# A change to a kernel

A Trainium2 kernel in raw Bass. Each change is traced through the code before it is run; then its result is given, and at the end why.

## The inputs

From the reference program:

~~~python
D_MODEL = 1024
BATCH = 1
SEQ = 256
DEPTH = 1
HEAD_DIM = 64
MOBA_HEADS = 4
MOBA_BLOCK = 256
MOBA_TOPK = 3
MOBA_Q_CHUNK = 32
FOX_HEADS = 4
ATTN_Q_BLOCK = 128
CONV_CH = 256
CONV_K = 31
MLA_HEADS = 4
MLA_Q_LORA = 256
MLA_KV_LORA = 128
MLA_NOPE = 64
MLA_ROPE = 32
MLA_V = 64
ROPE_THETA = 10000.0
BRANCH_W = 256
N_BRANCH = 4
N_GROUPS = 4
EXPERTS_PER_GROUP = 8
N_EXPERTS = N_GROUPS * EXPERTS_PER_GROUP
TOPK_IN_GROUP = 2
EXPERT_FF = 256
MOE_ROW_BLOCK = 128
NORM_EPS = 1e-6
NEG_INF = -1e30
MOBA_W = MOBA_HEADS * HEAD_DIM
FOX_W = FOX_HEADS * HEAD_DIM
IN_COLS = 3 * MOBA_W + 3 * FOX_W + FOX_HEADS + 2 * CONV_CH + MLA_Q_LORA + MLA_KV_LORA + MLA_ROPE
kernel_name = "hybrid_moba_fox_conv_mla_hmoe"
_drawn_inputs = setup_inputs
def setup_inputs(seed: int = 0) -> dict:
    key = jax.random.key(seed)
    ks = jax.random.split(key, 26)
    f32 = jnp.float32
    nrm = lambda k, shape, sc: jax.random.normal(k, shape, f32) * sc
    L = DEPTH
    return {
        "x": nrm(ks[0], (BATCH, SEQ, D_MODEL), 1.0),
        "norm1_g": 1.0 + nrm(ks[1], (L, D_MODEL), 0.02),
        "w_in": nrm(ks[2], (L, D_MODEL, IN_COLS), D_MODEL ** -0.5),
        "b_forget": 4.0 + nrm(ks[3], (L, FOX_HEADS), 0.5),
        "conv_w": nrm(ks[4], (L, CONV_K, CONV_CH), CONV_K ** -0.5),
        "conv_b": nrm(ks[5], (L, CONV_CH), 0.02),
        "conv_ln_g": 1.0 + nrm(ks[6], (L, CONV_CH), 0.02),
        "conv_ln_b": nrm(ks[7], (L, CONV_CH), 0.02),
        "mla_gq": 1.0 + nrm(ks[8], (L, MLA_Q_LORA), 0.02),
        "mla_wuq": nrm(ks[9], (L, MLA_Q_LORA, MLA_HEADS * (MLA_NOPE + MLA_ROPE)), MLA_Q_LORA ** -0.5),
        "mla_gkv": 1.0 + nrm(ks[10], (L, MLA_KV_LORA), 0.02),
        "mla_wukv": nrm(ks[11], (L, MLA_KV_LORA, MLA_HEADS * (MLA_NOPE + MLA_V)), MLA_KV_LORA ** -0.5),
        "w_gate": nrm(ks[12], (L, N_BRANCH, D_MODEL, D_MODEL), D_MODEL ** -0.5),
        "b_gate": nrm(ks[13], (L, N_BRANCH, D_MODEL), 0.02),
        "w_branch": nrm(ks[14], (L, N_BRANCH, BRANCH_W, D_MODEL), BRANCH_W ** -0.5),
        "w_out": nrm(ks[15], (L, D_MODEL, D_MODEL), D_MODEL ** -0.5),
        "norm2_g": 1.0 + nrm(ks[16], (L, D_MODEL), 0.02),
        "w_router_group": nrm(ks[17], (L, D_MODEL, N_GROUPS), D_MODEL ** -0.5),
        "b_router_group": nrm(ks[18], (L, N_GROUPS), 0.01),
        "w_router_expert": nrm(ks[19], (L, D_MODEL, N_EXPERTS), D_MODEL ** -0.5),
        "b_router_expert": nrm(ks[20], (L, N_EXPERTS), 0.01),
        "w_exp_gate": nrm(ks[21], (L, N_EXPERTS, D_MODEL, EXPERT_FF), D_MODEL ** -0.5),
        "w_exp_up": nrm(ks[22], (L, N_EXPERTS, D_MODEL, EXPERT_FF), D_MODEL ** -0.5),
        "w_exp_down": nrm(ks[23], (L, N_EXPERTS, EXPERT_FF, D_MODEL), EXPERT_FF ** -0.5),
        "final_g": 1.0 + nrm(ks[24], (D_MODEL,), 0.02),
    }
def setup_inputs(seed=0):
    import zlib
    import numpy as np
    out = dict(_drawn_inputs(seed))
    spreads = {}
    factors = {'conv_ln_b': 15.98,
     'mla_gq': 3.167,
     'mla_gkv': 4.641,
     'b_gate': 3.142,
     'b_router_group': 14.304,
     'b_router_expert': 27.202,
     'final_g': 23.252,
     'b_forget': 24.696,
     'conv_b': 5.073,
     'conv_ln_g': 8.0,
     'norm2_g': 4.47}
    for name, (base, spread) in spreads.items():
        noise = np.random.default_rng([zlib.crc32(name.encode()), seed]).standard_normal(out[name].shape)
        drawn = base * np.exp(spread * noise) if base else spread * noise
        out[name] = __import__('jax').numpy.asarray(drawn.astype(out[name].dtype))
    for name, factor in factors.items():
        out[name] = (out[name] * factor).astype(out[name].dtype)
    return out
~~~

## The kernel

This version passes the check below. Parts that the changes do not touch are left out, as marked.

~~~python
from contextlib import ExitStack
import numpy as np
import concourse.bass as bass
from concourse import mybir
F32 = mybir.dt.float32
F32R = mybir.dt.float32r
I32 = mybir.dt.int32
ALU = mybir.AluOpType
ACT = mybir.ActivationFunctionType
AXX = mybir.AxisListType.X
P = 128
D = 1024
T = 256
TT = T // P
KD = D // P
# ... lines 16 to 47 left out
W_IN_UNITS = [("cq", 2052, 2308), ("ckv", 2308, 2468), ("fox_v", 1280, 1540), ("fox_q", 768, 1024),
# ... lines 49 to 51 left out
NIN = len(W_IN_UNITS)
# ... lines 53 to 58 left out
FIRST_SCORES = 6
# ... lines 60 to 97 left out
def after(engine, semaphore, value):
    if not isinstance(value, int) or value > 0:
        engine.wait_ge(semaphore, value)
def trunk_kernel(nc, A, out):
    ctx = ExitStack()
    with ctx:
        placed = {}
        def sb(name, shape, dt=F32):
            tensor = ctx.enter_context(nc.sbuf_tensor(name, shape, dt))
            placed[name] = nc.sbuf_base - 4 * int(np.prod(shape[1:]))
            return tensor
        def alias(name, of, at, n, dt):
            return nc.alloc_sbuf_tensor_at(name, [P, n], dt, offset=placed[of] + 4 * at)[:, :]
        names = """params_in ident_in tables_in norm_in wmla_in bias_in router_in
            sumsq xroot xscaled params_ps params_sb half_params xt_ps first_half x_hi x_split
            w_hi w_lo part_done proj_evac branch_ps
# ... lines 114 to 116 left out
            wrot_ready zeros_ready consts_ready mla_ps mla_evac rope_mul
            fox_f fox_exp fox_ln fox_ready fox_ps cum_ready
            score_ps conv_a_sb logit_ready row_max neg_max prob_exp prob_ready pt_ps pt_sb pv_ps attn_ready
            branch_w_hi branch_w_lo branch_x_hi branch_x_lo gate_t merged tmp_mul merge_hi merge_split
            tile_done h_ready wr_ready h_sq h_root h_rstd hs_hi hs_split hst_ps hst_sb_act dve_copies logits_ps router_exp router_tables
            rank_ps total_ps counts_sb sel_ready gather_ps xe_ready key_ready columns_ps places_ready rows_ps order_ready over_ready
            wselt_ps selt_sb hid_ps gate_ps hid_t hid_ready hidt_ps hidt_sb y_ps y_hi y_split o_ps
            last_first_half last_quarter last_ps half_added diagonal_ready final_g_ps final_g_ready final_sq final_root final_rstd first_half_out
            redone out_ready stored router_chain sel_part sel_chain step_chain x_chain acc_ready order_chain wsel_part
            slot_weight wsel_ready over_moved warm""".split()
# ... lines 127 to 131 left out
        EX = sb("expert_slots", [P, 12 * SLOT])
# ... lines 133 to 136 left out
            return EX[:, mixer_area + at:mixer_area + at + n]
        RAW = [area(i * RAWW, 8 * 260) for i in range(NRAW)]
        BRAW = [area(NRAW * RAWW + i * BRW, BRW) for i in range(NRAW)]
        kb_at = NRAW * (RAWW + BRW)
        KB = {b: area(kb_at + i * 1024, 1024).rearrange("p (h t) -> p h t", h=HEADS) for i, b in enumerate((3, 1, 0))}
        KPE = area(kb_at + 3072, 1024).rearrange("p (h t) -> p h t", h=HEADS)
        VMLA = area(kb_at + 4096, 512).rearrange("p (t c) -> p t c", t=TT)
        MH = alias("merged_hi", "expert_slots", mixer_area + 4 * SLOT, KD * T, F32R)
        XH = sb("act_hi", [P, KD * T], F32R)
        XL = sb("act_lo", [P, KD * T], F32R)
        WHL = sb("w_parts", [P, 2, NPART * PARTW], F32R)
        WH, WL = WHL[:, 0, :], WHL[:, 1, :]
        H = sb("residual", [P, TT, D])
        M = sb("merged_t", [P, KD * T])
        ML = alias("merged_lo", "merged_t", 0, KD * T, F32R)
        SEL = sb("select", [P, TT, STEP_SLOTS], F32R)
        SELT = sb("select_t", [P, 2, T], F32R)
        TABS = sb("shape_tables", [P, NKEEP])
        VEC = sb("vectors", [P, 258])
        SCR_N = 8516 + NTAB - NKEEP
        SCR = sb("scratch", [P, SCR_N])
# ... lines 158 to 195 left out
        UPAD = mx(2 * 286).rearrange("p (j t) -> p j t", j=2)
        CQV = mx(512)
        CQ = CQV.rearrange("p (j t) -> p j t", j=2)
        VM = CQV.rearrange("p (t c) -> p t c", t=TT)
# ... lines 200 to 210 left out
        VMAP = {3: VMLA, 1: VF, 0: VM}
# ... lines 212 to 224 left out
        OUT_ORDER = ((0, 0), (0, 1), (1, 0), (1, 1))
# ... lines 226 to 266 left out
        G2 = vv(KD)
# ... lines 268 to 279 left out
        WARM = vv(2)
# ... lines 281 to 298 left out
        bank = [ctx.enter_context(nc.psum_tensor(f"bank{i}", [P, 512], F32)) for i in range(8)]
        PA, PB, BRB, S0, S1, PT, PV, MISC = bank
        OUT = (S0, S1, PT, PV)
# ... lines 302 to 336 left out
        def part(w, q, cols=slice(0, 1024)):
            at = (q % NPART) * PARTW
            return w[:, at + cols.start:at + cols.stop]
# ... lines 340 to 403 left out
        def _(sp):
            for t in range(TT):
                sp.dma_start(H[:, t, :], x_v[:, t, :]).then_inc(x_tile_in[t], 16)
            def load_unit(n):
                if n >= NRAW:
                    sp.wait_ge(s.w_lo, 2 * (n - NRAW) + 2)
                dst, src = unit_dma(n)
                if n:
                    sp.dma_start(dst, src).then_inc(raw_in[n % NRAW], 16)
                else:
                    sp.dma_start(dst[:, :, 0:P], src[:, :, 0:P]).then_inc(s.first_half, 16)
                    sp.dma_start(dst[:, :, P:2 * P], src[:, :, P:2 * P]).then_inc(raw_in[n % NRAW], 16)
            def load_branch(g):
                if g >= NRAW:
                    sp.wait_ge(s.branch_ps, g - NRAW + 1)
                dst, src = branch_dma(g)
                sp.dma_start(dst, src).then_inc(branch_in[g % NRAW], 16)
# ... lines 421 to 424 left out
            for n in range(UNITS):
# ... lines 426 to 436 left out
                if n == NRAW:
# ... lines 438 to 450 left out
                    sp.dma_start(G2, A["norm2_g"][0].rearrange("(p k) -> p k", k=KD)).then_inc(s.router_in, 16)
# ... lines 452 to 464 left out
            sp.dma_start(FG_COLS, A["final_g"].rearrange("(p k) -> p k", k=KD)).then_inc(s.router_in, 16)
            sp.dma_start(WR[:, :, 0:NG], A["w_router_group"][0].rearrange("(p k) n -> p k n", k=KD)).then_inc(s.router_in, 16)
            sp.dma_start(WR[:, :, NG:36], A["w_router_expert"][0].rearrange("(p k) n -> p k n", k=KD)).then_inc(s.router_in, 16)
# ... lines 468 to 471 left out
            sp.wait_ge(s.part_done, 2 * (NIN + NGATE) + KD - 2)
# ... lines 473 to 529 left out
        def _(pool):
            nc.gpsimd.memset(WARM, 0.0).then_inc(s.consts_ready, 1)
# ... lines 532 to 550 left out
            nc.gpsimd.tensor_tensor(EARLIER, counting.unsqueeze(1).to_broadcast([P, EG, EG]),
                                    counting.unsqueeze(2).to_broadcast([P, EG, EG]), ALU.subtract).then_inc(s.router_tables, 1)
            pool.wait_ge(s.router_tables, 2)
            nc.gpsimd.tensor_scalar(EARLIER, EARLIER, SMALLEST, None, ALU.mult).then_inc(s.router_tables, 1)
            pool.wait_ge(s.router_in, 64)
            nc.gpsimd.memset(WRP[:, :, 36:64], 0.0).then_inc(s.router_tables, 1)
        @block.scalar
        def _(act):
# ... lines 559 to 562 left out
            def warm_roots():
                nc.scalar.activation(WARM[:, 1:2], WARM[:, 0:1], ACT.Sqrt).then_inc(s.warm, 1)
            act.wait_ge(s.consts_ready, 2)
            warm_roots()
            for t in range(TT):
                act.wait_ge(x_tile_in[t], 16)
                nc.scalar.activation(M[:, t * D:(t + 1) * D], H[:, t, :], ACT.Square, accum_out=SS[:, t:t + 1]).then_inc(s.sumsq, 1)
# ... lines 570 to 585 left out
            for b in range(4):
                act.wait_ge(s.xt_ps, b + 1)
                for k in (2 * b, 2 * b + 1):
                    nc.scalar.activation(XH[:, k * T:(k + 1) * T], bank[4 + b][:, (k % 2) * T:(k % 2 + 1) * T], ACT.Copy,
                                         scale=G1[:, k:k + 1]).then_inc(s.x_hi, 1)
            def flat(ap):
                return ap.rearrange("p j t -> p (j t)")
            def exp_pair(p):
                b = PAIRS[p][0]
                scale = (96.0 if b == 3 else 64.0) ** -0.5
# ... lines 596 to 602 left out
            def attend(p):
                b, hp = PAIRS[p]
                for h in range(2):
# ... lines 606 to 608 left out
                    nc.scalar.activation((PTS, PTS2)[h], (PT, MISC)[h][:, 0:384], ACT.Copy).then_inc(s.pt_sb, 1)
                act.wait_ge(s.pv_ps, 2 * p + 2)
                nc.scalar.activation(YT[b][:, hp, :], PV[:, 0:T], ACT.Copy).then_inc(s.attn_ready, 1)
            def projection(n):
# ... lines 613 to 616 left out
                if kind.endswith("q"):
                    nc.scalar.activation(flat(Q[b]), pb[:, :], ACT.Copy).then_inc(s.proj_evac, 1)
                else:
                    act.wait_ge(s.zeros_ready, 2)
                    for h in range(HEADS):
                        r = slice(64 * (h % 2), 64 * (h % 2) + 64)
                        ins = nc.scalar.activation(KB[b][r, h, :], pb[r, (h // 2) * T:(h // 2 + 1) * T], ACT.Copy)
                    ins.then_inc(s.proj_evac, 1)
            def merged_hi(m):
                act.wait_ge(s.merged, NGATE - 8 + m // 2 + 1)
                for i in (m, m + 1):
                    nc.scalar.activation(MH[:, i * T:(i + 1) * T], M[:, i * T:(i + 1) * T], ACT.Copy, scale=0.5)\
                        .then_inc(s.merge_hi, 1)
            def branch_x_hi(i):
# ... lines 631 to 639 left out
                nc.scalar.activation(BXH, YT[b], ACT.Copy).then_inc(s.branch_x_hi, 1)
            def branch_w_hi(g):
# ... lines 642 to 646 left out
                nc.scalar.activation(BWH[g % 2], BRAW[g % NRAW].rearrange("p (j n) -> p j n", j=2), ACT.Copy)\
                    .then_inc(s.branch_w_hi, 1)
            split_hi(1)
            for n in range(NIN + NGATE + 1):
                g = n - 1 - NIN
                if g < 0:
                    split_hi(2 * n + 2)
                if g >= 0:
                    act.wait_ge(s.part_done, 2 * (NIN + g) + 2)
# ... lines 656 to 658 left out
                    for m in range(2):
                        c = i * 8 + u * 2 + m
                        nc.scalar.activation(TMPB[:, m * T:(m + 1) * T], (PA, PB)[g % 2][:, m * T:(m + 1) * T], ACT.Tanh,
                                             bias=HGB[:, c:c + 1], scale=0.5).then_inc(s.gate_t, 1)
                    split_hi(2 * n + 2)
                if n == 1:
                    act.wait_ge(s.part_done, 2)
                    nc.scalar.activation(flat(CQ), PA[:, :], ACT.Copy)
                    nc.scalar.activation(TMPA, PA[:, :], ACT.Square).then_inc(s.cq_step, 1)
                if n == 2:
                    act.wait_ge(s.part_done, 4)
                    nc.scalar.activation(CKV, PB[:, 0:T], ACT.Copy)
                    nc.scalar.activation(TMPB[:, 0:T], PB[:, 0:T], ACT.Square).then_inc(s.ckv_step, 1)
                if n == 3:
                    act.wait_ge(s.cq_step, 2)
                    act.wait_ge(s.ckv_step, 2)
                    root(TMPA[:, 0:T], MISC[:, 0:T], 256).then_inc(s.cq_step, 1)
                    root(TMPB[:, 0:T], MISC[:, T:2 * T], 128).then_inc(s.ckv_step, 1)
                    act.wait_ge(s.fox_f, 1)
                    nc.scalar.activation(FW[:, 16:24], FW[:, 8:16], ACT.Exp, scale=-1.0).then_inc(s.fox_exp, 1)
# ... lines 679 to 682 left out
                if n == 6:
                    act.wait_ge(s.part_done, 12)
                    act.wait_ge(s.kpe_ps, 1)
                    nc.scalar.activation(TMPB, PB[:, :], ACT.Copy).then_inc(s.conv_a_sb, 1)
                if n == 7:
                    act.wait_ge(s.part_done, 14)
                    act.wait_ge(s.mla_evac, 2)
                    nc.scalar.activation(TMPA, PA[:, :], ACT.Tanh, scale=0.5).then_inc(s.conv_t, 1)
                if n == 10:
                    act.wait_ge(s.part_done, 20)
                    nc.scalar.activation(VM[:, 0, :], PB[:, 0:T], ACT.Copy)
                    nc.scalar.activation(VM[:, 1, :], MISC[:, 0:T], ACT.Copy).then_inc(s.proj_evac, 1)
                p = (n - FIRST_SCORES) // 2
                if (n - FIRST_SCORES) % 2 == 0 and 1 <= p <= len(PAIRS):
                    attend(p - 1)
                split_hi(2 * n + 3)
                if (n - FIRST_SCORES) % 2 == 0 and 0 <= p < len(PAIRS):
                    exp_pair(p)
                if NIN <= n < NIN + NGATE and (n - NIN) % 4 == 0:
                    branch_x_hi((n - NIN) // 4)
                if NIN <= n + 1 < NIN + NGATE:
                    branch_w_hi(n + 1 - NIN)
# ... lines 705 to 709 left out
                if n == LN_AT + 2:
                    act.wait_ge(s.ln_step, 4)
                    root(LNV, MISC[:, 0:T], 256).then_inc(s.ln_step, 1)
# ... lines 713 to 715 left out
            for q in range(2 * (NIN + NGATE) + 4, 2 * UNITS):
                split_hi(q)
            act.wait_ge(s.warm, 1)
            warm_roots()
            for t in range(TT):
                act.wait_ge(s.h_ready, 2 * t + 2)
                nc.scalar.activation(XL[:, t * D:(t + 1) * D], H[:, t, :], ACT.Square, accum_out=SS[:, t:t + 1])\
# ... lines 723 to 726 left out
                def residual_hi():
                    act.wait_ge(s.h_rstd, t + 1)
                    nc.scalar.activation(by_k(XH[:, t * D:(t + 1) * D]), stripes(H[:, t, :]), ACT.Copy, scale=RS[:, t:t + 1])\
                        .then_inc(s.hs_hi, 1)
                residual_root()
                residual_hi()
                if t == 0:
                    for quarter in range(3):
                        act.wait_ge(s.hst_ps, quarter + 1)
                        nc.scalar.activation(M[:, quarter * 512:(quarter + 1) * 512], HT[quarter][:, :], ACT.Copy).then_inc(s.hst_sb_act, 1)
            act.wait_ge(s.total_ps, 1)
            nc.scalar.activation(CNT, S0[:, 0:NE], ACT.Copy).then_inc(s.counts_sb, 1)
            act.wait_ge(s.router_exp, 1)
            nc.scalar.activation(RB[:, 8:16], RB[:, 0:8], ACT.Exp).then_inc(s.router_exp, 1)
            act.wait_ge(s.router_exp, 3)
            nc.scalar.activation(RB[:, 18:20], RB[:, 16:18], ACT.Exp).then_inc(s.router_exp, 1)
            def tanh_gate(n, pair):
                after(act, s.hid_ps, n * 2 + pair + 1)
                if not (isinstance(n, int) and n == 0):
                    after(act, s.hid_ready, n * 2 + pair)
                nc.scalar.activation(TH[:, pair, :], hidden_bank(n, pair)[:, 0:FF], ACT.Tanh, scale=0.5).then_inc(s.hid_t, 1)
            def y_high(n, pair, half, gathering=False):
                after(act, s.y_ps, n * 4 + 2 * pair + half + 1)
                after(act, s.selt_sb, n * 2 + pair + 1)
                if gathering and half == 0:
                    act.wait_ge(s.o_ps, n * 4 + 2)
                nc.scalar.activation(y_part(0, half), y_bank(n, pair, half, gathering)[:, :], ACT.Copy,
                                     scale=WS[:, pair:pair + 1]).then_inc(s.y_hi, 1)
            def take_gathered(n, b, src):
                after(act, s.gather_ps, n * 4 + b + 1)
                for k in (2 * b, 2 * b + 1):
                    nc.scalar.activation(M[:, k * T:(k + 1) * T], src[:, (k % 2) * T:(k % 2 + 1) * T], ACT.Copy,
                                         scale=G2[:, k:k + 1]).then_inc(s.xe_ready, 1)
            def step(n, gathering=False):
                tanh_gate(n, 0)
                y_high(n, 0, 0)
                y_high(n, 0, 1)
                tanh_gate(n, 1)
                if gathering:
                    for b in range(4):
                        take_gathered(n + 1, b, gather_bank(n + 1, b))
                y_high(n, 1, 0, gathering)
                y_high(n, 1, 1, gathering)
            def first_step():
                tanh_gate(0, 0)
                tanh_gate(0, 1)
                y_high(0, 0, 0)
                y_high(0, 0, 1)
                for b in range(4):
                    take_gathered(1, b, gather_bank(1, b))
                y_high(0, 1, 0, True)
                y_high(0, 1, 1, True)
            act.wait_ge(s.router_in, 64)
            for b in range(4):
                take_gathered(0, b, bank[b])
            first_step()
            for n in range(1, STEPS - 1):
                step(n, True)
            count = act.value_load(LIST[0:1, NE:NE + 1], min_val=0, max_val=MAX_OVER)
            n = STEPS - 1
            tanh_gate(n, 0)
            act.wait_ge(s.final_g_ps, 1)
            for half in range(2):
                nc.scalar.activation(FG[:, half * 512:half * 512 + 512], (STEP_Y, SPARE)[half][:, :], ACT.Copy)\
                    .then_inc(s.final_g_ready, 1)
            tanh_gate(n, 1)
            act.wait_ge(s.warm, 2)
            warm_roots()
            y_high(n, 0, 0)
            y_high(n, 0, 1)
            act.wait_ge(s.y_ps, n * 4 + 3)
            nc.scalar.activation(LAST_Y[:, 0, :], HIDDEN[:, :], ACT.Copy, scale=WS[:, 1:2]).then_inc(s.y_hi, 1)
            def square(t, half, total):
                return nc.scalar.activation(SQUARES[2 * half + t], ACC[2 * t + half][:, :], ACT.Square, accum_out=total[:, t:t + 1])
            act.wait_ge(s.half_added, 1)
            square(0, 0, SS).then_inc(s.final_sq, 1)
            act.wait_ge(s.y_ps, n * 4 + 4)
            nc.scalar.activation(LAST_Y2[:, 0:T], STEP_Y[:, 0:T], ACT.Copy, scale=WS[:, 1:2]).then_inc(s.y_hi, 1)
            act.wait_ge(s.half_added, 2)
            square(1, 0, SS).then_inc(s.final_sq, 1)
            with act.If(count > 0):
                with act.Fori(0, count) as j:
                    for b in range(4):
                        take_gathered(j + STEPS, b, gather_bank(STEPS, b))
# ... lines 811 to 816 left out
                nc.scalar.activation(WARM[:, 1:2], WARM[:, 0:1], ACT.Sqrt).then_inc(s.redone, 1)
            act.end_ifs()
            act.wait_ge(s.final_sq, TT)
            for t in range(TT):
                nc.scalar.activation(SUMV[:, t:t + 1], SS[:, t:t + 1], ACT.Identity, bias=EPSV, scale=1.0 / D).then_inc(s.final_sq, 1)
            for t in range(TT):
# ... lines 823 to 825 left out
                nc.scalar.activation(RS[:, t:t + 1], MAXV[:, t:t + 1], ACT.Sqrt, bias=SUMV[:, t:t + 1], scale=1.0 / D)\
                    .then_inc(s.final_root, 1)
            for t in range(TT):
                act.wait_ge(s.final_rstd, t + 1)
                nc.scalar.activation(YOUT[:, t, 0:512], YOUT[:, t, 0:512], ACT.Copy, scale=RS[:, t:t + 1]).then_inc(s.first_half_out, 1)
        @block.vector
        def _(dve):
# ... lines 833 to 838 left out
            for t in range(TT):
                dve.wait_ge(s.xroot, t + 1)
                link(V.reciprocal(RS[:, t:t + 1], RS[:, t:t + 1]))
                V.tensor_scalar(M[:, t * D:(t + 1) * D], H[:, t, :], RS[:, t:t + 1], None, ALU.mult).then_inc(s.xscaled, 1)
            def split_lo(q):
                dve.wait_ge(s.w_hi, q + 1)
                for where, raw in part_copies(q):
                    ins = V.tensor_tensor(part_slice(WL, q, where), raw, f32(part_slice(WH, q, where)), ALU.subtract)
                ins.then_inc(s.w_lo, 1)
            split_lo(0)
            for k in range(KD):
                dve.wait_ge(s.x_hi, 2 * (k // 2) + 2)
                V.scalar_tensor_tensor(XL[:, k * T:(k + 1) * T], bank[4 + k // 2][:, (k % 2) * T:(k % 2 + 1) * T],
                                       G1[:, k:k + 1], f32(XH[:, k * T:(k + 1) * T]), ALU.mult, ALU.subtract)\
                    .then_inc(s.x_split, 1)
            steps = [0]
            def conv_steps(count):
                for _ in range(count):
# ... lines 857 to 862 left out
                    src = UPAD[:, j, k:k + T]
# ... lines 864 to 869 left out
            def logits(p):
                b, hp = PAIRS[p]
                scale = (96.0 if b == 3 else 64.0) ** -0.5
# ... lines 873 to 898 left out
                V.tensor_scalar(NMAX, MAXV, -scale, None, ALU.mult).then_inc(s.neg_max, 1)
# ... lines 900 to 908 left out
            def merge(g):
# ... lines 910 to 912 left out
                if g < 4:
                    V.scalar_tensor_tensor(mc, TMPB, 1.0, BRB[:, :], ALU.add, ALU.mult).then_inc(s.tmp_mul, 1)
                else:
# ... lines 916 to 919 left out
                    V.scalar_tensor_tensor(TMPA, TMPB, 1.0, BRB[:, :], ALU.add, ALU.mult).then_inc(s.tmp_mul, 1)
# ... lines 921 to 928 left out
            for n in range(NIN + NGATE + 1):
# ... lines 930 to 932 left out
                if n == 2:
                    dve.wait_ge(s.params_ps, 1)
                    V.tensor_copy(PAR, MISC[:, 0:NROWS]).then_inc(s.params_sb, 1)
# ... lines 936 to 960 left out
                if n == 4:
# ... lines 962 to 965 left out
                    V.tensor_copy(Q[3].rearrange("p j t -> p (j t)"), S1[:, :]).then_inc(s.mla_evac, 1)
# ... lines 967 to 971 left out
                    V.tensor_tensor(QPE, TMPA[:, 0:T], TMPA[:, T:2 * T], ALU.add).then_inc(s.mla_evac, 1)
# ... lines 973 to 977 left out
                    ins.then_inc(s.mla_evac, 1)
                    dve.wait_ge(s.mla_ps, 4)
                    V.tensor_copy(VMLA.rearrange("p t c -> p (t c)"), BRB[:, :]).then_inc(s.mla_evac, 1)
# ... lines 981 to 1042 left out
            def residual_lo(t, half):
                dve.wait_ge(s.hs_hi, t + 1)
                k = slice(half * KD // 2, (half + 1) * KD // 2)
                V.scalar_tensor_tensor(by_k(XL[:, t * D:(t + 1) * D])[:, k, :], stripes(H[:, t, :])[:, k, :], RS[:, t:t + 1],
                                       f32(by_k(XH[:, t * D:(t + 1) * D]))[:, k, :], ALU.mult, ALU.subtract).then_inc(s.hs_split, 1)
            residual(0)
            dve.wait_ge(s.router_in, 64)
            V.tensor_tensor(WRP[:, :, 0:36], WR, G2.unsqueeze(2).to_broadcast([P, KD, 36]), ALU.mult).then_inc(s.wr_ready, 1)
# ... lines 1051 to 1054 left out
            V.tensor_copy(M[:, 3 * 512:4 * 512], HT[3][:, :]).then_inc(s.dve_copies, 1)
# ... lines 1056 to 1252 left out
            def y_low(n, pair, half, gathering=False):
                after(dve, s.y_hi, n * 4 + 2 * pair + half + 1)
                V.scalar_tensor_tensor(y_part(1, half), y_bank(n, pair, half, gathering)[:, :],
                                       WS[:, pair:pair + 1], f32(y_part(0, half)),
                                       ALU.mult, ALU.subtract).then_inc(s.y_split, 1)
            def hidden(n, pair):
# ... lines 1259 to 1262 left out
                V.scalar_tensor_tensor(TH[:, pair, :], TH[:, pair, :], 0.5, hidden_bank(n, pair)[:, FF:2 * FF], ALU.mult, ALU.mult)\
                    .then_inc(s.hid_ready, 1)
# ... lines 1265 to 1327 left out
            V.tensor_tensor(DIAGONAL.rearrange("p (q k) -> p q k", k=KD), ident.unsqueeze(2).to_broadcast([P, P, KD]),
                            FG_COLS.unsqueeze(1).to_broadcast([P, P, KD]), ALU.mult).then_inc(s.diagonal_ready, 1)
# ... lines 1330 to 1335 left out
            V.scalar_tensor_tensor(LAST_Y[:, 1, :], HIDDEN[:, :], WS[:, 1:2], f32(LAST_Y[:, 0, :]), ALU.mult, ALU.subtract)\
                .then_inc(s.y_split, 1)
# ... lines 1338 to 1343 left out
            V.tensor_scalar(LAST_Y2[:, T:2 * T], SPARE[:, 0:T], WS[:, 1:2], None, ALU.mult).then_inc(s.y_split, 1)
            dve.wait_ge(s.final_sq, 2)
            link(first_half(1))
            with dve.If(count > 0):
                with dve.Fori(0, count) as j:
                    place(j + STEPS, j + (STEPS - 2), lambda c, t: OVER[:, c, t:t + 1])
                    after(dve, s.sel_chain, j * 2 + (2 * STEPS + 2))
                    after(dve, s.wsel_ready, j * 2 + (2 * STEPS + 2))
                    V.tensor_scalar(OVER, OVER, -1.0 * STEP_SLOTS, None, ALU.add).then_inc(s.over_moved, 1)
                    after(dve, s.over_moved, j + 1)
# ... lines 1354 to 1367 left out
        def _(pe):
            mm = nc.tensor.matmul
            def transpose(dst, src):
                k = src.shape[0]
                return nc.tensor.transpose(dst, src, ident[0:k, 0:k])
# ... lines 1373 to 1379 left out
            xs = M[:, :].rearrange("p (t q k) -> p t q k", t=TT, k=KD)
            for t in range(TT):
                pe.wait_ge(s.xscaled, t + 1)
                for k in range(KD):
                    ins = transpose(bank[4 + k // 2][:, (k % 2) * T + t * P:(k % 2) * T + (t + 1) * P], xs[:, t, :, k])
# ... lines 1385 to 1387 left out
            def three(dst, wh, wl, xh, xl, first, last):
                mm(dst, wh, xh, start=first, stop=False)
                mm(dst, wl, xh, start=False, stop=False)
                return mm(dst, wh, xl, start=False, stop=last)
            def act_tile(k, c=slice(0, T)):
                a = slice(k * T + c.start, k * T + c.stop)
                return XH[:, a], XL[:, a]
            def project(q, dst, wait_x=False):
                pe.wait_ge(s.w_lo, q + 1)
                for k in range(KD):
                    if wait_x:
                        pe.wait_ge(s.x_split, k + 1)
                    c = slice(k * 128, (k + 1) * 128)
                    ins = three(dst, part(WH, q, c), part(WL, q, c), *act_tile(k), k == 0, k == KD - 1)
                ins.then_inc(s.part_done, 1)
                return ins
            def project_tokens(n, dsts, ncol):
                for h in range(2):
                    q = 2 * n + h
                    pe.wait_ge(s.w_lo, q + 1)
                    for t in range(TT):
                        for k in range(4 * h, 4 * h + 4):
                            xh, xl = act_tile(k, slice(t * P, (t + 1) * P))
                            c = slice((k % 4) * ncol, (k % 4 + 1) * ncol)
                            wh, wl = part(WH, q, c), part(WL, q, c)
                            mm(dsts[t], xh, wh, start=(k == 0), stop=False)
                            mm(dsts[t], xl, wh, start=False, stop=False)
                            ins = mm(dsts[t], xh, wl, start=False, stop=(k == KD - 1))
                    ins.then_inc(s.part_done, 1)
            def channel_sum(dst, tiles, done):
                for j, tile in enumerate(tiles):
                    ins = mm(dst, ones_mat, tile, start=(j == 0), stop=(j == len(tiles) - 1))
# ... lines 1420 to 1422 left out
            def scores(p):
# ... lines 1424 to 1426 left out
                else:
                    pe.wait_ge(s.kpe_ready, 1)
                    pe.wait_ge(s.mla_evac, 4)
                if b != 3:
                    pe.wait_ge(s.proj_evac, 2 if b == 1 else 4)
# ... lines 1432 to 1452 left out
                            lhs, rhs = ones_mat[r, :], CB[r, 2 * hp + h, 0:n]
                        ins = mm((S0, S1)[h][:, c], lhs, rhs, start=False, stop=True, skip_group_check=True)
                ins.then_inc(s.score_ps, 1)
            def transpose_probs(p):
                for h in range(2):
                    pe.wait_ge(s.prob_ready, 2 * p + h + 1)
                    if p:
                        pe.wait_ge(s.pt_sb, 2 * p - 1 + h)
                    if h and FIRST_SCORES + 2 * (p + 1) >= NIN:
                        pe.wait_ge(s.proj_evac, 5)
                    for i in range(3):
                        ins = transpose((PT, MISC)[h][:, i * P:(i + 1) * P], PR[:, h, i * P:(i + 1) * P])
                    ins.then_inc(s.pt_ps, 1)
            def attend(p):
                b, hp = PAIRS[p]
                v = VMAP[b]
                if p:
                    pe.wait_ge(s.attn_ready, p)
                if b == 0:
                    pe.wait_ge(s.proj_evac, 5)
                pe.wait_ge(s.pt_sb, 2 * p + 2)
# ... lines 1474 to 1481 left out
            for n in range(NIN + NGATE):
                pg = (PA, PB)[n % 2]
                if n == 1:
                    pe.wait_ge(s.params_in, 16 * 7)
                    transpose(MISC[:, 0:NROWS], ROWP[0:NROWS, :]).then_inc(s.params_ps, 1)
                if n == 3:
# ... lines 1488 to 1490 left out
                    channel_sum(MISC[:, 0:T], halves(TMPA), s.cq_step)
                    pe.wait_ge(s.ckv_step, 1)
                    channel_sum(MISC[:, T:2 * T], [TMPB[:, 0:T]], s.ckv_step)
                if n == 4:
# ... lines 1495 to 1512 left out
                    for t in range(TT):
                        ins = mm(BRB[:, t * T:(t + 1) * T], CKV[:, t * P:(t + 1) * P], WUKV[:, 256:512], start=True, stop=True)
                    ins.then_inc(s.mla_ps, 1)
                if n == 5:
                    pe.wait_ge(s.krope_sb, 1)
                    pe.wait_ge(s.mla_evac, 1)
# ... lines 1519 to 1522 left out
                    mm(MISC[:, 0:4], tri0, FLOG[:, 0, :], start=True, stop=True)
                    mm(MISC[:, 4:8], ones_mat, FLOG[:, 0, :], start=True, stop=False)
                    mm(MISC[:, 4:8], tri0, FLOG[:, 1, :], start=False, stop=True)
                    rows_at = (slice(0, HEADS), slice(64, 64 + HEADS))
                    for r in rows_at:
                        mm(MISC[r, T:T + P], FLOG[:, 0, :], tri0, start=True, stop=True)
                    for r in rows_at:
                        mm(MISC[r, T + P:2 * T], FLOG[:, 0, :], ones_mat, start=True, stop=False)
                    for r in rows_at:
                        ins = mm(MISC[r, T + P:2 * T], FLOG[:, 1, :], tri0, start=False, stop=True)
                    ins.then_inc(s.fox_ps, 1)
                p = (n - FIRST_SCORES) // 2
                if (n - FIRST_SCORES) % 2 == 0 and 0 <= p <= len(PAIRS):
# ... lines 1536 to 1541 left out
                if n == LN_AT + 1:
                    pe.wait_ge(s.conv_out, 2)
                    channel_sum(MISC[:, 0:T], [CACC[:, j, :] for j in range(2)], s.ln_step)
                if n == LN_AT + 2:
                    pe.wait_ge(s.ln_step, 3)
                    channel_sum(MISC[:, 0:T], halves(LNT), s.ln_step)
                if n == 2:
                    pe.wait_ge(s.cq_step, 1)
                    project_tokens(n, [PA[:, 0:260], S0[:, 0:260]], 260)
                elif n == 9:
                    pe.wait_ge(s.proj_evac, 3)
                    pe.wait_ge(s.pt_sb, 2)
                    project_tokens(n, [PB[:, 0:T], MISC[:, 0:T]], 256)
                else:
                    if n == 3:
                        pe.wait_ge(s.ckv_step, 1)
                        pe.wait_ge(s.krope_sb, 1)
                    elif n == 4:
                        pe.wait_ge(s.fox_f, 1)
                    elif n == 5:
                        pe.wait_ge(s.proj_evac, 1)
                    elif n == 6:
                        pe.wait_ge(s.proj_evac, 2)
                    elif n == 7:
                        pe.wait_ge(s.conv_a_sb, 1)
                    elif n == 8:
                        pe.wait_ge(s.conv_t, 1)
                    elif n == NIN:
                        pe.wait_ge(s.proj_evac, 4)
                    elif n == NIN + 1:
                        pe.wait_ge(s.proj_evac, 5)
                    elif n > NIN + 1:
                        pe.wait_ge(s.gate_t, 2 * (n - NIN - 1))
                    for m in range(2):
                        ins = project(2 * n + m, pg[:, m * T:(m + 1) * T], n == 0 and m == 0)
                if n < NIN:
                    continue
                g = n - NIN
                pe.wait_ge(s.branch_x_lo, g // 4 + 1)
                if g:
                    pe.wait_ge(s.tmp_mul, g)
                pe.wait_ge(s.branch_w_lo, g + 1)
                for m in range(2):
                    c = slice(m * 128, (m + 1) * 128)
                    for j in range(2):
                        ins = three(BRB[:, m * T:(m + 1) * T], BWH[g % 2][:, j, c], BWL[g % NRAW][:, j, c], BXH[:, j, :], BXL[:, j, :],
                                    j == 0, j == 1)
                ins.then_inc(s.branch_ps, 1)
            pe.wait_ge(s.logit_ready, 2 * len(PAIRS))
            pe.wait_ge(s.attn_ready, len(PAIRS))
            def out_part(m, t):
                q = 2 * (NIN + NGATE) + m
                a = slice(m * T + t * P, m * T + (t + 1) * P)
                xh, xl = MH[:, a], ML[:, a]
                for half in range(2):
                    c = slice(half * 512, half * 512 + 512)
                    dst = OUT[2 * t + half][:, :]
                    mm(dst, xh, part(WH, q, c), start=(m == 0), stop=False)
                    mm(dst, xl, part(WH, q, c), start=False, stop=False)
                    ins = mm(dst, xh, part(WL, q, c), start=False, stop=(m == KD - 1))
# ... lines 1602 to 1604 left out
            for turn in range(KD + TILE_LAG):
                if turn < KD:
                    pe.wait_ge(s.w_lo, 2 * (NIN + NGATE) + turn + 1)
# ... lines 1608 to 1622 left out
            for t in range(TT):
                for k in range(KD):
# ... lines 1625 to 1628 left out
                    ins = mm(S0[at:at + 64, t * P:(t + 1) * P], WRP[:, k, :], M[:, (t * KD + k) * P:(t * KD + k + 1) * P],
# ... lines 1630 to 1636 left out
            def keep_awake(b, count, columns=512):
                for _ in range(count):
                    mm(bank[b][:, 0:columns], M[:, 0:P], M[:, 0:columns], start=True, stop=True)
            for i, (t, half) in enumerate(OUT_ORDER):
                ins = mm(ACC[i][:, :], ident, H[:, t, half * 512:half * 512 + 512], start=True, stop=True)
            ins.then_inc(s.acc_ready, 1)
            pe.wait_ge(s.sel_ready, 1)
            o32 = RB[:, RB_O32:RB_O32 + TT * NE].rearrange("p (t e) -> p t e", t=TT)
            mm(PB[:, 0:NE], tri0, o32[:, 0, :], start=True, stop=True).then_inc(s.rank_ps, 1)
            mm(BRB[:, 0:NE], ones_mat, o32[:, 0, :], start=True, stop=False)
            mm(BRB[:, 0:NE], tri0, o32[:, 1, :], start=False, stop=True).then_inc(s.rank_ps, 1)
            mm(S0[:, 0:NE], ones_mat, o32[:, 0, :], start=True, stop=False)
            mm(S0[:, 0:NE], ones_mat, o32[:, 1, :], start=False, stop=True).then_inc(s.total_ps, 1)
            keep_awake(0, 1, T)
            xe = M[:, :].rearrange("p (k c) -> p k c", k=KD)
            xh4 = XH[:, :].rearrange("p (t k q) -> p t k q", t=TT, k=KD)
            xl4 = XL[:, :].rearrange("p (t k q) -> p t k q", t=TT, k=KD)
            def gather_part(n, b):
                if b == 0:
                    after(pe, s.sel_chain, n * 2 + 2)
                if isinstance(n, int):
                    if (n == 1 and b == 1) or b == 3:
                        pe.wait_ge(s.xe_ready, n * 8 + (2 if b == 1 else 4 if n == 1 else 6))
                else:
                    if b == 1:
                        pe.wait_ge(s.hid_ready, n * 2)
                    if b >= 2:
                        pe.wait_ge(s.xe_ready, n * 8 + 2 * b - 2)
                for k in (2 * b, 2 * b + 1):
                    dst = gather_bank(n, b)[:, (k % 2) * T:(k % 2 + 1) * T]
                    for t in range(TT):
                        sel = SEL[:, t, :]
                        mm(dst, xh4[:, t, k, :], sel, start=(t == 0), stop=False)
                        ins = mm(dst, xl4[:, t, k, :], sel, start=False, stop=(t == TT - 1))
                ins.then_inc(s.gather_ps, 1)
            def select_t(n, pair):
                if pair == 0:
                    after(pe, s.wsel_ready, n * 2 + 2)
                    after(pe, s.hidt_sb, n * 2)
                else:
                    after(pe, s.selt_sb, n * 2 + 1)
                for t in range(TT):
                    ins = transpose(TURNED[:, t * P:(t + 1) * P], WSEL[:, t, pair * P:(pair + 1) * P])
                ins.then_inc(s.wselt_ps, 1)
# ... lines 1681 to 1692 left out
            def hidden(n, pair, awake=None):
                if n:
                    after(pe, s.hid_ready, n * 2 + pair)
                if pair == 0 and n:
                    pe.wait_ge(s.xe_ready, n * 8 + KD)
                for up, signal in enumerate((s.gate_ps, s.hid_ps)):
                    for position, _, _ in tiles(n, pair):
                        arrived(position, up)
                        if awake is not None and not up:
                            keep_awake(awake, 1)
                    if n == 0 and pair and up:
                        hidden_t(0, 0)
                    for k in range(KD):
                        if n == 0 and pair == 0:
                            if not up:
                                pe.wait_ge(s.xe_ready, max(k + 1, 2))
# ... lines 1709 to 1716 left out
            def over_hidden(n, pair, j):
                pe.wait_ge(s.hid_ready, n * 2 + pair)
                pe.wait_ge(s.xe_ready, n * 8 + KD)
# ... lines 1720 to 1725 left out
            def hidden_t(n, pair):
                after(pe, s.hid_ready, n * 2 + pair + 1)
                if pair:
                    after(pe, s.selt_sb, n * 2 + 2)
                h2 = TH[:, pair, :].rearrange("p (f j) -> p f j", j=2)
                for j in range(2):
                    ins = transpose(turned_bank(n, pair)[:, j * P:(j + 1) * P], h2[:, :, j])
                ins.then_inc(s.hidt_ps, 1)
            def down(n, pair, half, gathering=False):
                if half == 0:
                    after(pe, s.hidt_sb, n * 2 + pair + 1)
                    after(pe, s.y_split, n * 4 + 2 * pair)
                    if n == 0 and pair == 0:
                        pe.wait_ge(s.order_ready, 1)
                elif n == 0 and pair == 0:
                    pe.wait_ge(s.hid_ready, 2)
                if half == 0:
                    for position, _, _ in tiles(n, pair):
                        arrived(position, 2)
                if pair and gathering and n:
                    pe.wait_ge(s.xe_ready, n * 8 + KD + 2 + 2 * half)
                for j in range(2):
                    for position, at, width in tiles(n, pair):
# ... lines 1749 to 1758 left out
            def last_step(n):
                select_t(n, 0)
                hidden(n, 0)
                scatter(n - 1, 1)
                hidden_t(n, 0)
                select_t(n, 1)
# ... lines 1765 to 1768 left out
                pe.wait_ge(s.hid_ready, n * 2 + 1)
                keep_awake(0, AWAKE)
# ... lines 1771 to 1773 left out
                keep_awake(1, 2)
                hidden_t(n, 1)
                keep_awake(1, 2)
# ... lines 1777 to 1784 left out
                pe.wait_ge(s.y_split, n * 4 + 3)
# ... lines 1786 to 1797 left out
                for t in range(TT):
# ... lines 1799 to 1801 left out
                    pe.wait_ge(s.y_split, n * 4 + 4)
                    mm(ACC[2 * t + 1][:, T:2 * T], lhs, LAST_Y2[:, T:2 * T], start=False, stop=True, skip_group_check=True)\
                        .then_inc(s.o_ps, 1)
            def over_down(n, pair, half, j):
                if half == 0:
                    pe.wait_ge(s.hidt_sb, n * 2 + pair + 1)
                    pe.wait_ge(s.y_split, n * 4 + 2 * pair)
# ... lines 1809 to 1814 left out
            def scatter_part(n, pair, t, half):
                after(pe, s.y_split, n * 4 + 2 * pair + half + 1)
                lhs = SELT[:, pair, t * P:(t + 1) * P]
                mm(ACC[2 * t + half][:, :], lhs, y_part(0, half), start=False, stop=False, skip_group_check=True)
                ins = mm(ACC[2 * t + half][:, :], lhs, y_part(1, half), start=False, stop=True, skip_group_check=True)
                if half:
                    ins.then_inc(s.o_ps, 1)
            def scatter(n, pair):
                for t, half in OUT_ORDER:
                    scatter_part(n, pair, t, half)
            def scatter_half(n, pair, half):
                for t in range(TT):
                    scatter_part(n, pair, t, half)
            def step(n):
                if n == 1:
                    pe.wait_ge(s.xe_ready, 2 * KD - 2)
                if n:
                    select_t(n, 0)
                hidden(n, 0)
                if n:
                    scatter(n - 1, 1)
                hidden_t(n, 0)
                select_t(n, 1)
                down(n, 0, 0)
                down(n, 0, 1)
                hidden(n, 1)
                pe.wait_ge(s.y_split, n * 4 + 2)
                gather_part(n + 1, 0)
                gather_part(n + 1, 1)
                hidden_t(n, 1)
# ... lines 1845 to 1848 left out
                scatter(n, 0)
            def first_step():
                hidden(0, 0)
                hidden(0, 1)
                select_t(0, 0)
                down(0, 0, 0)
                select_t(0, 1)
# ... lines 1856 to 1863 left out
                scatter(0, 0)
            def first_gather(k):
                return bank[k // 2][:, (k % 2) * T:(k % 2 + 1) * T]
            for t in range(TT):
                pe.wait_ge(s.sel_chain, t + 1)
                for low, parts in enumerate((xh4, xl4)):
                    pe.wait_ge(*((s.hs_split, 2 * t + 2) if low else (s.hs_hi, t + 1)))
                    for k in range(KD):
# ... lines 1872 to 1877 left out
                        if t == TT - 1 and low and k % 2:
                            ins.then_inc(s.gather_ps, 1)
# ... lines 1880 to 1884 left out
            with pe.If(count > 0):
                with pe.Fori(0, count) as j:
                    n = j + STEPS
                    pe.wait_ge(s.y_hi, n * 4)
                    pe.wait_ge(s.y_split, n * 4)
                    for b in range(4):
                        gather_part(n, b)
                    select_t(n, 0)
                    over_hidden(n, 0, j)
                    hidden_t(n, 0)
                    select_t(n, 1)
# ... lines 1896 to 1898 left out
                    scatter(n, 0)
# ... lines 1900 to 1902 left out
                    scatter(n, 1)
# ... lines 1904 to 1922 left out
~~~

## The check

Each version is built for the chip and then run in the instruction-level simulator with its race detector on. The run must end, and the outputs must be finite and agree with the reference within bounds. A version can fail by a data race, a semaphore race, a deadlock, NaN or inf, wrong values, a read of memory that it has not written, or a refusal by the build. The simulator fills memory that was never written with NaN and refuses most reads of bytes that still belong to an earlier tile. The race detector takes semaphore waits and drains, with what follows from them, as order. Queue order serves between TensorE's matmuls and transposes, except in the row-tile case below; on another engine it does not order a compute instruction's write after an earlier compute instruction's read, whatever the distance. It also counts as data races, when nothing orders them, two engines on one PSUM bank and 32-partition quadrant, reads included; two matmuls from different row tiles of one tiling mode into one bank and quadrant; and two Pool instructions in which different Q7 cores both read or both write the same 16 partitions, the cores being counted from each operand's start partition. A wait on an engine's compute instruction covers its earlier compute instructions. Most reads of SBUF or PSUM bytes last written under another tensor's name are refused, padding included.

## Change 1, to the kernel above

~~~diff
--- before.py
+++ after.py
@@ -142,8 +142,8 @@
         KPE = area(kb_at + 3072, 1024).rearrange("p (h t) -> p h t", h=HEADS)
         VMLA = area(kb_at + 4096, 512).rearrange("p (t c) -> p t c", t=TT)
         MH = alias("merged_hi", "expert_slots", mixer_area + 4 * SLOT, KD * T, F32R)
-        XH = sb("act_hi", [P, KD * T], F32R)
-        XL = sb("act_lo", [P, KD * T], F32R)
+        XHL = sb("act_parts", [P, 2, KD * T], F32R)
+        XH, XL = XHL[:, 0, :], XHL[:, 1, :]
         WHL = sb("w_parts", [P, 2, NPART * PARTW], F32R)
         WH, WL = WHL[:, 0, :], WHL[:, 1, :]
         H = sb("residual", [P, TT, D])
@@ -1398,7 +1398,13 @@
                     if wait_x:
                         pe.wait_ge(s.x_split, k + 1)
                     c = slice(k * 128, (k + 1) * 128)
-                    ins = three(dst, part(WH, q, c), part(WL, q, c), *act_tile(k), k == 0, k == KD - 1)
+                    xh, xl = act_tile(k)
+                    if k == 0:
+                        mm(dst, part(WH, q, c), xh, start=True, stop=False)
+                        mm(dst, part(WH, q, c), xl, start=False, stop=False)
+                    else:
+                        mm(dst.unsqueeze(1).to_broadcast([P, 2, T]), part(WH, q, c), XHL[:, :, k * T:(k + 1) * T], start=False, stop=False)
+                    ins = mm(dst, part(WL, q, c), xh, start=False, stop=k == KD - 1)
                 ins.then_inc(s.part_done, 1)
                 return ins
             def project_tokens(n, dsts, ncol):
~~~

### Trace

1. Hunk 1 replaces two SBUF tensors, `act_hi` and `act_lo`, each [P, 2048] F32R, with one `act_parts` [P, 2, 2048]; `XH` and `XL` become its halves. Hunk 2 changes `project`: for k = 0 the `WH` matmuls stay separate. For k = 1..7 one matmul takes `WH` as stationary and `XHL[:, :, k*T:(k+1)*T]` as moving, with output `dst.unsqueeze(1).to_broadcast([P, 2, T])`. The `WL` matmul now comes last. Banks touched are `PA` and `PB`; no semaphore changes.

2. Space: the old pair took 2 * 2048 * 4 = 16384 bytes per partition, and so does the new tensor. Growth is zero. The halves stay 8192 bytes apart, and everything allocated later keeps its place.

3. Do the readers of `XH` and `XL` still work on a view? `XH[:, k * T:(k + 1) * T]`, `XH[:, a]` and `XH[:, :].rearrange("p (t k q) -> ...")` each need a two-dimensional view of contiguous columns. `XHL[:, 0, :]` gives [P, 2048] with step 1. `WH, WL = WHL[:, 0, :], WHL[:, 1, :]` has the same form, and the printed uses index columns only. Any use of the old names in left-out lines cannot be checked.

4. Who writes the bytes under the new name? ScalarE writes `XH[:, k*T...]` with `x_hi`; VectorE writes `XL[:, k*T...]` with `x_split`. Both write through views of `act_parts`, which is also the tensor that the new matmul reads. The moving operand covers columns kT..kT+255 of both halves and nothing between them, because its middle step is 2048 elements within one partition. That is a later dimension along the partition and stays inside the 4096-element row.

5. Is the `XL` slice complete before the earlier read? For n = 0, m = 0, `pe.wait_ge(s.x_split, k + 1)` precedes both matmuls. At k = 0 it waits for 1, at k = 1 for 2, at k = 7 for 8. The subtraction that raises `x_split` waited for `x_hi` at `2 * (k // 2) + 2`, so the `XH` slice is covered too. Later projections follow these waits on TensorE.

6. Are the overwrites after the projections still ordered? `XL` is overwritten by the Square after `h_ready`, and `XH` by `residual_hi` after `h_rstd`. These follow the output projection, and `part_done` still sits on the last matmul of each `project`. The new reads precede that matmul in program order, and MATMULs complete in order.

7. Size limits: the moving operand is [128, 2, 256], 512 columns, exactly the maximum. The output names 512 elements but spans 256 fp32 columns. For m = 0 these are columns 0..255 and for m = 1 columns 256..511, always one 2 KiB bank. The shapes agree at [128, 2, 256], the stationary operand is [128, 128], and all 128 rows keep one row tile.

8. What happens to the written bits? At k = 0, `start=True` clears the bank's bits and sets those of the 256 columns while overwriting; the next matmul adds `WH*XL`. At k = 1 the repeated output has `start=False`. Column 0 is named as element 0 and as element 256. The PSUM rule is per output element: add where the bit is set. By it, element 0 adds `WH*XH` and element 256 adds `WH*XL`. k = 4 and k = 7 do likewise. For m = 1, the start clears m = 0's bits, but that group is finished and its data remains.

9. Could the second addition read the value from before the first? The warning about a destination named twice concerns DMA, where the read and write are separate. TensorE streams one column at a time, so two visits to a column lie 256 columns apart. The Trainium skill does not say outright what a matmul does with a zero output step. If the model gathered all old values first, `WH*XH` would vanish for seven of eight k and the values would be badly wrong. Nothing printed closes this beyond the per-element rule.

10. Arithmetic: the order was `WH*XH`, `WL*XH`, `WH*XL`; now `WL*XH` comes last. Products and their count are unchanged, so only fp32 rounding differs. `stop` falls on the last matmul at k = 7.

11. Ranking: no race, space or initialisation fault was found. The riskiest access is the zero-step PSUM output. The accumulation rule with `start=False`, after k = 0 set every bit, supports two additions. The forecast is a pass, with lost additions in that output as the main remaining risk and a build refusal second.

Verdict before the run: it passes the check (chance of passing: 60 in 100).

### Result

The version was refused by the build.

~~~text
AssertionError: Matmult output 0 (bank0): the access pattern [[512, 128], [0, 2], [1, 256]] ([step, count] pairs, steps in elements) names some elements more than once. No semaphore wait can go between two writes of one instruction, and bass does not define which of them stays (an accumulating DMA loses additions). Name each element once, or split the instruction into several, each waiting for the one before to complete.
  line 1926, in kernel: trunk_kernel(nc, aps, out)
  line 1367, in trunk_kernel: @block.tensor
  line 1582, in _: ins = project(2 * n + m, pg[:, m * T:(m + 1) * T], n == 0 and m == 0)
  line 1406, in project: mm(dst.unsqueeze(1).to_broadcast([P, 2, T]), part(WH, q, c), XHL[:, :, k * T:(k + 1) * T], start=False, stop=False)
~~~

## Why change 1 failed

Another version passed the same check. Against the failing version (the hunks that bear on the fault; 11 others are left out):

~~~diff
--- before.py
+++ after.py
@@ -142,8 +142,8 @@
         KPE = area(kb_at + 3072, 1024).rearrange("p (h t) -> p h t", h=HEADS)
         VMLA = area(kb_at + 4096, 512).rearrange("p (t c) -> p t c", t=TT)
         MH = alias("merged_hi", "expert_slots", mixer_area + 4 * SLOT, KD * T, F32R)
-        XHL = sb("act_parts", [P, 2, KD * T], F32R)
-        XH, XL = XHL[:, 0, :], XHL[:, 1, :]
+        XH = sb("act_hi", [P, KD * T], F32R)
+        XL = sb("act_lo", [P, KD * T], F32R)
         WHL = sb("w_parts", [P, 2, NPART * PARTW], F32R)
         WH, WL = WHL[:, 0, :], WHL[:, 1, :]
         H = sb("residual", [P, TT, D])
@@ -1398,13 +1401,7 @@
                     if wait_x:
                         pe.wait_ge(s.x_split, k + 1)
                     c = slice(k * 128, (k + 1) * 128)
-                    xh, xl = act_tile(k)
-                    if k == 0:
-                        mm(dst, part(WH, q, c), xh, start=True, stop=False)
-                        mm(dst, part(WH, q, c), xl, start=False, stop=False)
-                    else:
-                        mm(dst.unsqueeze(1).to_broadcast([P, 2, T]), part(WH, q, c), XHL[:, :, k * T:(k + 1) * T], start=False, stop=False)
-                    ins = mm(dst, part(WL, q, c), xh, start=False, stop=k == KD - 1)
+                    ins = three(dst, part(WH, q, c), part(WL, q, c), *act_tile(k), k == 0, k == KD - 1)
                 ins.then_inc(s.part_done, 1)
                 return ins
             def project_tokens(n, dsts, ncol):
~~~

The build refuses the new matmul in `project`: `mm(dst.unsqueeze(1).to_broadcast([P, 2, T]), part(WH, q, c), XHL[:, :, k * T:(k + 1) * T], start=False, stop=False)`. For n = 0, `pg` is `PA`, which is bank0, and `dst` is 256 of its 512 columns. The broadcast inserts a step of 0 with count 2, which gives the printed `[[512, 128], [0, 2], [1, 256]]`. That names 512 elements per partition but only 256 distinct ones, each twice.

The build stops at the first such call in program order, which is n = 0, m = 0 at k = 1, the first trip into the `else` branch. The message prints steps and counts only, so the pattern itself does not tell m = 0 from m = 1. At k = 0 the output is plain `dst`.

The deciding rule comes from the message: an instruction's output must name each element once, because no semaphore wait fits between two writes of one instruction and the result of the overlap is not defined. The zero step lies in the output. The moving operand `XHL[:, :, ...]` is not what the message objects to.

The repair restores `three(...)` with plain `dst`, so the `XH` and `XL` products become separate matmuls that accumulate in turn. This removes the repeated output and does not merely silence the check. The return to `act_hi` and `act_lo` goes with it, but the packed tensor is not named by the refusal.

On a chip. The build refuses this version, so no program exists and nothing reaches a chip.

The trace in hindsight. Step 9 went wrong. It reached `dst.unsqueeze(1).to_broadcast([P, 2, T])` and asked whether both additions land. It then set the warning about a destination named more than once aside as one that "concerns DMA", and let the PSUM accumulation rule of step 8 stand in for permission to repeat an output element. That rule says whether a write adds or overwrites according to the written bit; it does not say that one instruction may visit an element twice. Step 8 had already applied it to both visits of column 0 within one instruction, which the rule does not cover. Step 9 even noted that nothing printed closed the question beyond that rule, yet step 11 forecast a pass and put a build refusal only second.

Step 7 computed the telling figures, 512 elements named over 256 columns, and used them only as a size check. They already show the duplicate in the printed code. The DMA page's reason, that no semaphore wait can go between two writes of one DMA, is the reason the message gives for the matmul.

The findings on space, views, waits and operand sizes are not contradicted by the message. Whether the sums would have come out right was not run.

To carry over. When an edit broadcasts or unsqueezes an instruction's output, compare the number of elements its access pattern names with the number of distinct ones. A zero step with a count above 1 in a matmul's output is refused by this build, even when `start=False` is meant to accumulate.
